# A change to a kernel

A Trainium2 kernel in raw Bass. Each change is traced through the code before it is run; then its result is given, and at the end why.

## The inputs

From the reference program:

~~~python
D_MODEL = 1024
BATCH = 1
SEQ = 512
DEPTH = 2
CHUNK = 64
EPS = 1e-6
D_RNN = 1536
RNN_BLOCKS = 16
BLOCK_W = D_RNN // RNN_BLOCKS
CONV_WIDTH = 4
LRU_C = 8.0
HEAD_DIM = 64
N_Q_HEADS = D_MODEL // HEAD_DIM
N_KV_HEADS = 2
GROUP = N_Q_HEADS // N_KV_HEADS
WINDOW = 128
WINDOW_CHUNKS = WINDOW // CHUNK
KEYS_PER_BLOCK = WINDOW_CHUNKS * CHUNK
NEG_INF = -1e30
D_FF = ((8 * D_MODEL // 3 + 255) // 256) * 256
kernel_name = "yoco_rglru_swa_sink_alibi_sandwich"
_drawn_inputs = setup_inputs
def setup_inputs(seed: int = 0) -> dict:
    key = jax.random.key(seed)
    ks = jax.random.split(key, 24)
    n_a = DEPTH // 2
    n_b = DEPTH - n_a
    f32 = jnp.float32
    nrm = lambda k, shape, fan: jax.random.normal(k, shape, f32) * fan ** -0.5
    gain = lambda k, shape: 1.0 + 0.05 * jax.random.normal(k, shape, f32)
    a0 = jax.random.uniform(ks[9], (n_a, D_RNN), f32, 0.9, 0.999)
    sig = a0 ** (1.0 / LRU_C)
    return {
        "x": jax.random.normal(ks[0], (BATCH, SEQ, D_MODEL), f32),
        "a_w_in": nrm(ks[1], (n_a, D_MODEL, 2 * D_RNN), D_MODEL),
        "a_conv_w": nrm(ks[2], (n_a, CONV_WIDTH, D_RNN), CONV_WIDTH),
        "a_conv_b": 0.01 * jax.random.normal(ks[3], (n_a, D_RNN), f32),
        "a_w_rg": nrm(ks[4], (n_a, RNN_BLOCKS, BLOCK_W, BLOCK_W), BLOCK_W),
        "a_b_rg": 0.01 * jax.random.normal(ks[5], (n_a, RNN_BLOCKS, BLOCK_W), f32),
        "a_w_ig": nrm(ks[6], (n_a, RNN_BLOCKS, BLOCK_W, BLOCK_W), BLOCK_W),
        "a_b_ig": 0.01 * jax.random.normal(ks[7], (n_a, RNN_BLOCKS, BLOCK_W), f32),
        "a_lam": jnp.log(sig / (1.0 - sig)),
        "a_w_out": nrm(ks[8], (n_a, D_RNN, D_MODEL), D_RNN),
        "kv_norm": gain(ks[10], (D_MODEL,)),
        "w_kv": nrm(ks[11], (D_MODEL, 2 * N_KV_HEADS * HEAD_DIM), D_MODEL),
        "b_w_q": nrm(ks[12], (n_b, D_MODEL, N_Q_HEADS * HEAD_DIM), D_MODEL),
        "b_sinks": jax.random.normal(ks[13], (n_b, N_Q_HEADS), f32),
        "b_w_o": nrm(ks[14], (n_b, N_Q_HEADS * HEAD_DIM, D_MODEL), N_Q_HEADS * HEAD_DIM),
        "ffn_w_gu": nrm(ks[15], (DEPTH, D_MODEL, 2 * D_FF), D_MODEL),
        "ffn_w_down": nrm(ks[16], (DEPTH, D_FF, D_MODEL), D_FF),
        "mix_pre": gain(ks[17], (DEPTH, D_MODEL)),
        "mix_post": gain(ks[18], (DEPTH, D_MODEL)),
        "ffn_pre": gain(ks[19], (DEPTH, D_MODEL)),
        "ffn_post": gain(ks[20], (DEPTH, D_MODEL)),
    }
def setup_inputs(seed=0):
    import zlib
    import numpy as np
    out = dict(_drawn_inputs(seed))
    spreads = {}
    factors = {'a_b_rg': 23.658, 'a_b_ig': 8.0}
    for name, (base, spread) in spreads.items():
        noise = np.random.default_rng([zlib.crc32(name.encode()), seed]).standard_normal(out[name].shape)
        drawn = base * np.exp(spread * noise) if base else spread * noise
        out[name] = __import__('jax').numpy.asarray(drawn.astype(out[name].dtype))
    for name, factor in factors.items():
        out[name] = (out[name] * factor).astype(out[name].dtype)
    return out
~~~

## The kernel

This version passes the check below. Parts that the changes do not touch are left out, as marked.

~~~python
import concourse.bass as bass
from concourse import mybir
from contextlib import ExitStack
F32 = mybir.dt.float32
F32R = mybir.dt.float32r
BF16 = mybir.dt.bfloat16
I32 = mybir.dt.int32
ALU = mybir.AluOpType
ACT = mybir.ActivationFunctionType
AX = mybir.AxisListType
P = 128
D, S, R, FF = 1024, 512, 1536, 2816
DC, RC, FC = D // P, R // P, FF // P
TC = S // P
BW = 96
HD, HEADS, CHUNK = 64, 16, 64
EPS = 1e-6
MASKED = 1e33
W_COLS = 1024
# ... lines 20 to 22 left out
T_DN = [T_GU[0] + 2 * FC, 0]
T_KV = T_DN[0] + FC
T_Q = T_KV + 2
T_O = T_Q + DC
T_GU[1] = T_O + DC
T_DN[1] = T_GU[1] + 2 * FC
T_END = T_DN[1] + FC
LAST_K = 4
RI_AT = [0, 256, 640 - 128]
RI_PAIRS = [[0, 1], [0, 1, 2], [1, 2]]
RI_COLS = 896
# ... lines 34 to 45 stand in the diff
    t -= 4
    while t >= 0 and is_gate_tile(t):
        t -= 4
    return t
def dmas_of(t):
    return 2 if T_Q <= t < T_GU[1] else 1
# ... lines 52 to 61 left out
        self.sem, self.n = sem, 0
# ... lines 63 to 66 left out
def trunk(nc, x, a_w_in, a_conv_w, a_conv_b, a_w_rg, a_b_rg, a_w_ig, a_b_ig, a_lam, a_w_out,
          kv_norm, w_kv, b_w_q, b_sinks, b_w_o, ffn_w_gu, ffn_w_down,
          mix_pre, mix_post, ffn_pre, ffn_post, out):
    at = {"top": (nc.sbuf_base + 63) // 64 * 64}
    def sb(name, shape, dt=F32, offset=None):
        n = 2 if dt == BF16 else 4
        for d in shape[1:]:
            n *= d
        if offset is None:
            offset = at["top"]
            at["top"] += (n + 31) // 32 * 32
        at[name] = offset
        return nc.alloc_sbuf_tensor_at(name, shape, dt, offset=offset)
# ... lines 80 to 82 left out
    raw = sb("raw", [P, 4, W_COLS])
    w_hi = sb("w_hi", [P, 4, W_COLS], F32R)
    w_lo = sb("w_lo", [P, 4, W_COLS], F32R)
# ... lines 86 to 90 left out
    ident = sb("ident", [P, P])
# ... lines 92 to 96 left out
    rnn = sb("rnn", [P, R_ROWS])
    half_b = sb("half_b", [P, 2 * RC])
# ... lines 99 to 105 stand in the diff
    U = at["top"]
    y_hi = sb("y_hi", [P, RC, S], F32R)
    y_lo = sb("y_lo", [P, RC, S], F32R)
    xc = sb("xc", [P, 3, S])
    xc_hi = sb("xc_hi", [P, 3, S], F32R)
    xc_lo = sb("xc_lo", [P, 3, S], F32R)
    t_u = sb("t_u", [P, 3, S])
    t_i = sb("t_i", [P, 3, S])
    e_u = sb("e_u", [P, 3, S])
    root01 = sb("root01", [P, 2, S])
    gate = sb("gate", [P, 3, S], F32, at["work"])
    root2 = sb("root2", [P, S], F32, at["work"] + 3 * S * 4)
# ... lines 118 to 125 stand in the diff
    hid_f = sb("hid_f", [P, FC, 2, S], F32, U)
    end_f = at["top"]
# ... lines 128 to 146 stand in the diff
    win_v = a_w_in[0].rearrange("(k p) (g m c) -> p k g m c", p=P, g=2, c=P)
    wout_v = a_w_out[0].rearrange("(k p) n -> k p n", p=P)
# ... lines 149 to 151 left out
    q_v = b_w_q[0].rearrange("(k p) (g m d) -> p k g m d", p=P, g=2, d=HD)
    o_v = b_w_o[0].rearrange("(g m d) n -> g m d n", g=2, d=HD)
# ... lines 154 to 158 left out
    last_tile = [T_OUT + RC - 1, T_DN[0] + FC - 1, T_O + DC - 1, T_DN[1] + FC - 1]
    with ExitStack() as ctx:
        ps = ctx.enter_context(nc.psum_tensor("ps", [P, 8, S], F32))
        def bank(b):
            return ps[:, b, :]
        def acc(t):
# ... lines 165 to 171 stand in the diff
        gain_landed = sem("gain_landed")
        post_landed = sem("post_landed")
# ... lines 174 to 182 left out
        params_ready = sem("params_ready")
# ... lines 184 to 189 left out
        w_hi_ready = sem("w_hi_ready")
        w_lo_ready = sem("w_lo_ready")
        tiles_done = sem("tiles_done")
        acc_ready = sem("acc_ready")
# ... lines 194 to 213 left out
        silu_ready = sem("silu_ready")
        hid_ready = sem("hid_ready")
# ... lines 216 to 222 stand in the diff
        v_ready = sem("v_ready")
        q_read = sem("q_read")
        qhi_ready = sem("qhi_ready")
        qlo_ready = sem("qlo_ready")
        s_ready = sem("s_ready")
        s_read = sem("s_read")
        max_ready = sem("max_ready")
        p_exp = sem("p_exp")
        den_ready = sem("den_ready")
        p0_ready = sem("p0_ready")
        p1_ready = sem("p1_ready")
        pt_ready = sem("pt_ready")
        phi_ready = sem("phi_ready")
        plo_ready = sem("plo_ready")
        o_ready = sem("o_ready")
        ohi_ready = sem("ohi_ready")
        olo_ready = sem("olo_ready")
# ... lines 240 to 245 left out
        def _(sp):
            def raw_free(t):
                if raw_before(t) >= 0:
                    sp.wait_ge(w_lo_ready, raw_before(t) + 1)
            def chunks(t, src):
                raw_free(t)
                dst = raw[:, t % 4, :].rearrange("p (k n) -> p k n", n=P)
                sp.dma_start(dst, src).then_inc(raw_landed[t % 4], 16)
            def rows(t, src):
                raw_free(t)
                sp.dma_start(raw[:, t % 4, :], src).then_inc(raw_landed[t % 4], 16)
            def load_in(t):
                g, p = t // 8, t % 8
                half, m = (1, 3 * g + p) if p < 3 else (0, 3 * g + p - 3)
                chunks(t, win_v[:, :, half, m, :])
            def load_gates(t):
# ... lines 262 to 264 left out
                else:
                    sp.wait_ge(w_lo_ready, t - 8 + 1)
                for b, r0, n, k, p0 in ri_parts:
                    lo = RI_AT[k] + BW * b
                    sp.dma_start(ri_raw[p0:p0 + n, which, lo:lo + BW], rg_v[which][r0:r0 + n, b, g, :])\
                        .then_inc(ri_landed[which], 16)
            def load_gains(b):
                if b == 0:
                    sp.wait_ge(w_lo_ready, T_OUT)
# ... lines 274 to 313 left out
            for m in range(DC):
                t = T_O + m
                raw_free(t)
                for g in range(2):
                    sp.dma_start(raw[HD * g:HD * g + HD, t % 4, :], o_v[g, m, :, :]).then_inc(raw_landed[t % 4], 16)
# ... lines 319 to 326 left out
        def _(pool):
            steps = Count(pool_steps)
            def then(ins):
                pool.wait_ge(pool_steps, steps.inc(ins))
            nc.gpsimd.memset(eps[:, :], EPS)
            nc.gpsimd.memset(ones_row[:, :], 1.0)
            then(nc.gpsimd.memset(ident[:, :], 0.0))
            nc.gpsimd.affine_select(out=ident[:, :], in_=ident[:, :], compare_op=ALU.not_equal, fill=1.0, base=0,
                                    pattern=[[-1, P]], channel_multiplier=1).then_inc(ident_ready, 1)
# ... lines 336 to 342 stand in the diff
                pool.wait_ge(gelu_ready, c + 1)
                pool.wait_ge(state_ready, c + 1)
                nc.gpsimd.tensor_tensor(t_i[:, j, :], t_i[:, j, :], gate[:, j, :], ALU.mult).then_inc(y_ready, 1)
                pool.wait_ge(yhi_ready, c + 1)
                nc.gpsimd.tensor_tensor(y_lo[:, c, :], t_i[:, j, :], y_hi[:, c, :].bitcast(F32), ALU.subtract)\
                    .then_inc(ylo_ready, 1)
            def scale_rows(t):
                pool.wait_ge(raw_landed[t % 4], raw_count(t))
                col = R_KV if t < T_Q else R_Q
# ... lines 352 to 372 stand in the diff
                if t >= T_END:
                    return
                if is_gate_tile(t):
                    which = t % 8 - R_TILE
                    act.wait_ge(ri_landed[which], 96 * (t // 8 + 1))
                elif T_KV <= t < T_O:
                    act.wait_ge(raw_scaled, scaled_index(t) + 1)
                else:
                    act.wait_ge(raw_landed[t % 4], raw_count(t))
                if t >= 4:
                    act.wait_ge(tiles_done, t - 3)
                if is_gate_tile(t):
                    nc.scalar.copy(w_hi[:, t % 4, 0:RI_COLS], ri_raw[:, t % 8 - R_TILE, :]).then_inc(w_hi_ready, 1)
                else:
                    nc.scalar.copy(w_hi[:, t % 4, :], raw[:, t % 4, :]).then_inc(w_hi_ready, 1)
# ... lines 388 to 392 left out
            def x_high(b, t):
                act.wait_ge(turned, TC * (b + 1) + t + 1)
                nc.scalar.copy(x_hi[:, :, t * P:(t + 1) * P], turned_in(t)).then_inc(xhi_ready, 1)
# ... lines 396 to 419 left out
            nc.scalar.activation(sp_t[:, 1, :], sp_t[:, 0, :], ACT.Exp, scale=-1.0).then_inc(lam_exp, 1)
            def tanh_i(g):
                for j in range(3):
                    c = 3 * g + j
                    act.wait_ge(tiles_done, 8 * g + I_TILE + 1)
# ... lines 425 to 498 left out
            def post(b, t):
                act.wait_ge(acc_ready, TC * b + t + 1)
# ... lines 501 to 524 left out
            def ffn(f):
                def silu(n):
                    act.wait_ge(tiles_done, T_GU[f] + 2 * n + 1)
                    nc.scalar.activation(hid_f[:, n, 1, :], bank(2 * n % 8), ACT.Silu).then_inc(silu_ready, 1)
                def hid_high(n):
                    act.wait_ge(hid_ready, FC * f + n + 1)
                    nc.scalar.copy(hid[:, n, 0, :], hid_f[:, n, 1, :]).then_inc(hidhi_ready, 1)
# ... lines 532 to 537 left out
                for k in range(FC - LAST_K):
                    split_hi(T_DN[f] + k + 3)
                    if k == 0:
                        hid_high(FC - 1)
# ... lines 542 to 603 stand in the diff
            for t in range(TC):
                post(3, t)
        @block.vector
        def _(dve):
            v = nc.vector
            steps = Count(dve_steps)
            def then(ins):
                dve.wait_ge(dve_steps, steps.inc(ins))
            def split_lo(t):
                if t >= T_END:
                    return
                dve.wait_ge(w_hi_ready, t + 1)
                if is_gate_tile(t):
                    v.tensor_tensor(w_lo[:, t % 4, 0:RI_COLS], ri_raw[:, t % 8 - R_TILE, :],
                                    w_hi[:, t % 4, 0:RI_COLS].bitcast(F32), ALU.subtract).then_inc(w_lo_ready, 1)
                else:
                    v.tensor_tensor(w_lo[:, t % 4, :], raw[:, t % 4, :], w_hi[:, t % 4, :].bitcast(F32), ALU.subtract)\
                        .then_inc(w_lo_ready, 1)
# ... lines 622 to 630 left out
            def normalise_x(t):
# ... lines 632 to 636 left out
                v.scalar_tensor_tensor(out=work[:, t % 2, :], in0=h[:, t, :], scalar=r, in1=acc(3), op0=ALU.mult,
                                       op1=ALU.mult).then_inc(hn_ready, 1)
# ... lines 639 to 650 left out
            v.tensor_copy(rnn[:, :], ps[:, 3, 0:R_ROWS]).then_inc(rnn_ready, 1)
# ... lines 652 to 657 left out
            def parameters():
# ... lines 659 to 665 left out
                for n in (11, 9, 7, 5, 3, 1):
                    then(v.tensor_tensor(sp_t[:, 0, :], sp_t[:, 0, :], sp_t[:, 2, :], ALU.mult))
                    then(v.tensor_scalar(sp_t[:, 0, :], sp_t[:, 0, :], 1.0 / n, None, ALU.add))
                then(v.tensor_tensor(sp_t[:, 0, :], sp_t[:, 0, :], sp_t[:, 1, :], ALU.mult))
                then(v.tensor_scalar(sp_t[:, 0, :], sp_t[:, 0, :], 2.0, None, ALU.mult))
                then(v.tensor_tensor(sp_t[:, 0, :], sp_t[:, 0, :], sp_t[:, 3, :], ALU.add))
                v.tensor_scalar(sp2[:, :], sp_t[:, 0, :], 2.0, None, ALU.mult)
                v.tensor_scalar(sp4[:, :], sp_t[:, 0, :], -4.0, None, ALU.mult)
                dve.wait_ge(params_landed, 16 * 8)
# ... lines 675 to 685 stand in the diff
                    v.scalar_tensor_tensor(out=t_i[:, j, :], in0=t_i[:, j, :], scalar=1.0, in1=xc[:, j, :],
                                           op0=ALU.add, op1=ALU.mult).then_inc(gated_xc, 1)
            def recurrence(g, j):
                c = 3 * g + j
                dve.wait_ge(roots_ready, c + 1)
                v.scalar_tensor_tensor(out=t_u[:, j, :], in0=e_u[:, j, :], scalar=1.0, in1=t_u[:, j, :],
                                       op0=ALU.add, op1=ALU.mult)
# ... lines 693 to 698 left out
            def conv(g, j):
                c = 3 * g + j
                src = bank((12 * g + j) % 8)
                dve.wait_ge(tiles_done, 8 * g + j + 1)
# ... lines 703 to 707 left out
                for back in (1, 2, 3):
                    tap = R_CONV_W + RC * (3 - back) + c
                    ins = v.scalar_tensor_tensor(out=xc[:, j, back:], in0=src[:, 0:S - back], scalar=rnn[:, tap:tap + 1],
# ... lines 711 to 757 left out
            def after_pre(b, t):
# ... lines 759 to 761 left out
                if b == 1:
                    v.tensor_scalar(work[:, 1, :], h[:, t, :], r, None, ALU.mult).then_inc(hn_ready, 1)
# ... lines 764 to 766 left out
                v.scalar_tensor_tensor(out=work[:, 1, :], in0=h[:, t, :], scalar=r, in1=gpre[:, :], op0=ALU.mult,
                                       op1=ALU.mult).then_inc(hn_ready, 1)
# ... lines 769 to 788 left out
            def ffn(f):
                def gated(n):
                    dve.wait_ge(tiles_done, T_GU[f] + 2 * n + 2)
# ... lines 792 to 804 left out
                for k in range(FC - LAST_K):
                    split_lo(T_DN[f] + k + 3)
                    if k == 0:
                        gated(FC - 1)
                    if k == 1:
# ... lines 810 to 900 stand in the diff
            for t in range(TC):
                after_post(3, t)
        @block.tensor
        def _(pe):
            def products(out_ps, hi_w, lo_w, hi_x, lo_x, first, final):
                nc.tensor.matmul(out_ps, hi_w, hi_x, start=first, stop=False)
                nc.tensor.matmul(out_ps, hi_w, lo_x, start=False, stop=False)
                return nc.tensor.matmul(out_ps, lo_w, hi_x, start=False, stop=final)
            def tile_ready(t):
                pe.wait_ge(w_lo_ready, t + 1)
# ... lines 911 to 916 left out
            def rows(t, tok, hi, lo, first, final):
                for half in range(2):
                    n = slice(half * S, half * S + S)
                    nc.tensor.matmul(bank(2 * tok + half), hi, w_hi[:, t % 4, n], start=first, stop=False)
                    nc.tensor.matmul(bank(2 * tok + half), hi, w_lo[:, t % 4, n], start=False, stop=False)
                for half in range(2):
                    n = slice(half * S, half * S + S)
                    ins = nc.tensor.matmul(bank(2 * tok + half), lo, w_hi[:, t % 4, n], start=False, stop=final)
                return ins
# ... lines 926 to 930 left out
            def token_half(b, i, first_tile, half):
# ... lines 932 to 934 left out
                pe.wait_ge(xlo_ready, TC * (b + 1) + 2 * half + 2)
                ins = columns(t, i, tok=slice(half * S // 2, (half + 1) * S // 2))
                if half == 1:
                    ins.then_inc(tiles_done, 1)
            def down(b, first_tile, n_tiles, hi, lo, order, bank_free, k_ready):
                for k in range(n_tiles - LAST_K):
                    tile_ready(first_tile + k)
                    k_ready(k)
                    for t in order:
                        if k == 0:
                            bank_free(t)
                        tok = slice(t * P, (t + 1) * P)
                        ins = rows(first_tile + k, t, hi(k)[:, tok], lo(k)[:, tok], k == 0, False)
                    ins.then_inc(tiles_done, 1)
            def drain(b, t, ks, first_tile, n_tiles, hi, lo, k_ready):
                tok = slice(t * P, (t + 1) * P)
                for k in ks:
# ... lines 952 to 955 left out
                    if t == TC - 1:
                        ins.then_inc(tiles_done, 1)
# ... lines 958 to 1005 left out
            def gate_bank_free(n, g):
# ... lines 1007 to 1012 left out
                before, j = (n - 8) // 12, (n - 8) % 12
                sem_of = [conv_ready, gelu_ready, tr_ready, ti_ready][j // 3]
                pe.wait_ge(sem_of, 3 * before + j % 3 + 1)
            def block_gates(g, which):
# ... lines 1017 to 1020 left out
                for m in range(3):
                    n = 12 * g + 6 + 3 * which + m
                    gate_bank_free(n, g)
                    ks = RI_PAIRS[m]
# ... lines 1025 to 1028 left out
                ins.then_inc(tiles_done, 1)
            for g in range(4):
                for p in range(6):
# ... lines 1032 to 1035 left out
                    columns(8 * g + p, (12 * g + p) % 8).then_inc(tiles_done, 1)
# ... lines 1037 to 1050 left out
            def ffn(f):
                token_half(2 * f, 3, T_GU[f], 1)
                for n in range(2, FC):
                    if n >= 4:
                        pe.wait_ge(hid_ready, FC * f + n - 3)
                    for u in range(2):
                        t = T_GU[f] + 2 * n + u
                        tile_ready(t)
                        columns(t, 2 * n % 8 + u).then_inc(tiles_done, 1)
# ... lines 1060 to 1062 left out
                def hid_ready_for(k):
                    pe.wait_ge(hidlo_ready, FC * f + k + 1)
                args = (T_DN[f], FC, lambda k: hid[:, k, 0, :], lambda k: hid[:, k, 1, :])
# ... lines 1066 to 1152 stand in the diff
        "w_kv", "b_w_q", "b_sinks", "b_w_o", "ffn_w_gu", "ffn_w_down", "mix_pre", "mix_post", "ffn_pre", "ffn_post"]
def kernel(**inputs):
# ... lines 1155 to 1167 left out
~~~

## The check

Each version is built for the chip and then run in the instruction-level simulator with its race detector on. The run must end, and the outputs must be finite and agree with the reference within bounds. A version can fail by a data race, a semaphore race, a deadlock, NaN or inf, wrong values, a read of memory that it has not written, or a refusal by the build. The simulator fills memory that was never written with NaN and refuses most reads of bytes that still belong to an earlier tile.

## Change 1, to the kernel above

~~~diff
--- before.py
+++ after.py
@@ -34,12 +34,9 @@
 R_TILE, I_TILE = 6, 7
 R_CONV_W, R_CONV_B, R_BRG, R_BIG, R_LAM, R_KV, R_Q, R_ROWS = 0, 48, 60, 72, 84, 96, 104, 112
 PAIRS_H = HEADS // 2
-STEPS = range(-1, PAIRS_H + 2)
-Q_BANK = [2, 3, 4, 5, 5, 5, 5, 5]
-Q_PARTS = [range(0, 2), range(2, 4), range(4, 6), range(6, 8)]
-def o_half(m, j):
-    pair, half = (m - 2, 1) if j == 1 else (m - 1, 0) if j == 3 else (-1, 0)
-    return (pair, half) if 0 <= pair < PAIRS_H else None
+WIN = 3 * CHUNK
+STEPS = range(-1, PAIRS_H)
+Q_BANK = [2, 3] + [2] * 6
 def is_gate_tile(t):
     return t < T_OUT and t % 8 >= R_TILE
 def raw_before(t):
@@ -99,7 +96,7 @@
     sp2 = sb("sp2", [P, RC])
     sp4 = sb("sp4", [P, RC])
     sp_t = sb("sp_t", [P, 4, RC])
-    dist = sb("dist", [P, 3 * CHUNK])
+    dist = sb("dist", [P, 3, WIN])
     slopes = sb("slopes", [P, HEADS])
     sinks_in = sb("sinks_in", [P, HEADS])
     sinks = sb("sinks", [P, DC, TC, 2])
@@ -118,8 +115,8 @@
     root = [root01[:, 0, :], root01[:, 1, :], root2[:, :]]
     end_a = at["top"]
     r_rows = sb("r_rows", [P, P], F32, at["e_u"])
-    dist_i = sb("dist_i", [P, 3 * CHUNK], I32, at["e_u"] + 4 * P)
-    dist_n = sb("dist_n", [P, 3 * CHUNK], F32, at["e_u"] + 8 * P)
+    dist_i = sb("dist_i", [P, WIN], I32, at["e_u"] + 4 * P)
+    dist_n = sb("dist_n", [P, WIN], F32, at["e_u"] + 8 * P)
     gain_row = sb("gain_row", [1, D], F32, at["y_lo"])
     at["top"] = U
     hid = sb("hid", [P, FC, 2, S], F32R)
@@ -128,19 +125,16 @@
     at["top"] = U
     o_hi = sb("o_hi", [P, DC, S], F32R)
     o_lo = sb("o_lo", [P, DC, S], F32R)
-    q = sb("q", [P, 2, S])
     q_hi = sb("q_hi", [P, 2, S], F32R)
     q_lo = sb("q_lo", [P, 2, S], F32R)
-    v_sb = sb("v_sb", [P, S])
-    k_hi = sb("k_hi", [P, S], F32R)
-    k_lo = sb("k_lo", [P, S], F32R)
-    v_hi = sb("v_hi", [P, TC, P], F32R)
-    v_lo = sb("v_lo", [P, TC, P], F32R)
-    va_hi = sb("va_hi", [P, TC, P], F32R)
-    va_lo = sb("va_lo", [P, TC, P], F32R)
-    s_sb = sb("s_sb", [P, 2, TC, 2, 3 * CHUNK])
-    p_hi = sb("p_hi", [P, 2, 4 * P], F32R)
-    p_lo = sb("p_lo", [P, 2, 4 * P], F32R)
+    k_hi = sb("k_hi", [P, CHUNK + S], F32R)
+    k_lo = sb("k_lo", [P, CHUNK + S], F32R)
+    v_diag = sb("v_diag", [P, 2 * TC, 2, CHUNK])
+    v_hi = sb("v_hi", [P, 2 * TC, P], F32R)
+    v_lo = sb("v_lo", [P, 2 * TC, P], F32R)
+    s_sb = sb("s_sb", [P, 2, TC, 3, 2, CHUNK])
+    p_hi = sb("p_hi", [P, 2, TC, P], F32R)
+    p_lo = sb("p_lo", [P, 2, TC, P], F32R)
     sm = sb("sm", [P, 2, 6, 2 * TC])
     end_b = at["top"]
     assert max(end_a, end_f, end_b) <= nc.sbuf_usable_end, (end_a, end_f, end_b, nc.sbuf_usable_end)
@@ -165,7 +159,8 @@
             return ps[:, 2 * t:2 * t + 2, :].rearrange("p b n -> p (b n)")
         def turned_in(t):
             return ps[:, 2 * t:2 * t + 2, :].rearrange("p b (k n) -> p (b k) n", n=P)
-        o_ps = ps[:, 6:8, :].rearrange("p b (j g n) -> p (b j) g n", g=2, n=P)
+        def turned_v(half):
+            return bank(half).rearrange("p (c n) -> p c n", n=P)
         def sem(name):
             return ctx.enter_context(nc.semaphore(name))
         x_landed = [sem(f"x_landed{c}") for c in range(TC)]
@@ -216,7 +211,9 @@
         hidhi_ready = sem("hidhi_ready")
         hidlo_ready = sem("hidlo_ready")
         dve_steps = sem("dve_steps")
-        v_read = sem("v_read")
+        kpad_ready = sem("kpad_ready")
+        klo_ready = sem("klo_ready")
+        vdiag_ready = sem("vdiag_ready")
         khi_ready = sem("khi_ready")
         v_turned = sem("v_turned")
         vhi_ready = sem("vhi_ready")
@@ -336,7 +333,7 @@
             nc.gpsimd.memset(ri_raw[:, :, :], 0.0).then_inc(zero_ready, 1)
             for n in range(HEADS):
                 nc.gpsimd.memset(slopes[:, n:n + 1], -(2.0 ** (-8.0 * (n + 1) / HEADS)))
-            nc.gpsimd.iota(dist_i[:, :], pattern=[[-1, 3 * CHUNK]], base=CHUNK, channel_multiplier=1)\
+            nc.gpsimd.iota(dist_i[:, :], pattern=[[-1, WIN]], base=CHUNK, channel_multiplier=1)\
                 .then_inc(consts_ready, 1)
             for c in range(RC):
                 j = c % 3
@@ -352,21 +349,26 @@
                 tile = raw[:, t % 4, :].rearrange("p (k n) -> p k n", n=P)
                 gains = rnn[:, col:col + DC].rearrange("p (k o) -> p k o", o=1).broadcast_to([P, DC, P])
                 nc.gpsimd.tensor_tensor(tile, tile, gains, ALU.mult).then_inc(raw_scaled, 1)
-            for t in range(T_KV, T_Q + 4):
+            def split_lo(t):
+                pool.wait_ge(w_hi_ready, t + 1)
+                nc.gpsimd.tensor_tensor(w_lo[:, t % 4, :], raw[:, t % 4, :], w_hi[:, t % 4, :].bitcast(F32),
+                                        ALU.subtract).then_inc(w_lo_ready, 1)
+            for t in range(T_KV, T_Q + 2):
                 scale_rows(t)
-            for m in STEPS:
-                if 2 <= m + 2 < PAIRS_H:
-                    pool.wait_ge(qhi_ready, m + 3)
-                    nc.gpsimd.tensor_tensor(q_lo[:, m % 2, :], q[:, m % 2, :], q_hi[:, m % 2, :].bitcast(F32),
-                                            ALU.subtract).then_inc(qlo_ready, 1)
-                if m + 4 < PAIRS_H + 3:
-                    t = T_Q + m + 4
-                    pool.wait_ge(w_lo_ready, t)
-                    pool.wait_ge(w_hi_ready, t + 1)
-                    nc.gpsimd.tensor_tensor(w_lo[:, t % 4, :], raw[:, t % 4, :], w_hi[:, t % 4, :].bitcast(F32),
-                                            ALU.subtract).then_inc(w_lo_ready, 1)
-                if m + 5 < PAIRS_H:
-                    scale_rows(T_Q + m + 5)
+            pool.wait_ge(acc_ready, 2 * TC)
+            nc.gpsimd.memset(v_diag[:, :, :, :], 0.0)
+            nc.gpsimd.memset(k_hi[:, 0:CHUNK].bitcast(F32), 0.0)
+            nc.gpsimd.memset(k_lo[:, 0:CHUNK].bitcast(F32), 0.0).then_inc(kpad_ready, 1)
+            scale_rows(T_Q + 2)
+            scale_rows(T_Q + 3)
+            pool.wait_ge(w_lo_ready, T_Q + 2)
+            split_lo(T_Q + 2)
+            split_lo(T_Q + 3)
+            scale_rows(T_Q + 4)
+            for t in range(T_Q + 4, T_O + 4):
+                split_lo(t)
+                if t + 1 < T_O:
+                    scale_rows(t + 1)
         @block.scalar
         def _(act):
             def split_hi(t):
@@ -542,62 +544,66 @@
             ffn(0)
             boundary(1)
             act.wait_ge(tiles_done, T_KV + 1)
-            nc.scalar.copy(k_hi[:, :], bank(0)).then_inc(khi_ready, 1)
+            act.wait_ge(kpad_ready, 1)
+            nc.scalar.mul(k_hi[:, CHUNK:], bank(0), HD ** -0.5).then_inc(khi_ready, 1)
             split_hi(T_Q + 2)
-            act.wait_ge(v_turned, 1)
-            nc.scalar.copy(v_hi[:, :, :], bank(6).rearrange("p (j n) -> p j n", n=P)).then_inc(vhi_ready, 1)
-            nc.scalar.copy(va_hi[0:HD, 1:TC, :], ps[0:HD, 7, P:S].rearrange("p (j n) -> p j n", n=P))\
-                .then_inc(vhi_ready, 1)
             def q_high(m):
-                act.wait_ge(q_read, m + 1)
-                nc.scalar.copy(q_hi[:, m % 2, :], q[:, m % 2, :]).then_inc(qhi_ready, 1)
+                act.wait_ge(tiles_done, T_Q + m + 1)
+                if m >= 2:
+                    act.wait_ge(s_ready, 2 * (m - 2) + 2)
+                nc.scalar.copy(q_hi[:, m % 2, :], bank(Q_BANK[m])).then_inc(qhi_ready, 1)
+            q_high(0)
+            split_hi(T_Q + 3)
+            for half in range(2):
+                act.wait_ge(v_turned, half + 1)
+                nc.scalar.copy(v_hi[:, 4 * half:4 * half + 4, :], turned_v(half)).then_inc(vhi_ready, 1)
+            q_high(1)
             def exponentials(m, js):
                 if js[0] == 0:
                     act.wait_ge(max_ready, m + 1)
                 for j in js:
-                    c0 = CHUNK if j == 0 else 0
                     for g in range(2):
                         n = 2 * j + g
-                        nc.scalar.activation(s_sb[:, m % 2, j, g, c0:], s_sb[:, m % 2, j, g, c0:], ACT.Exp,
+                        nc.scalar.activation(s_sb[:, m % 2, j, :, g, :], s_sb[:, m % 2, j, :, g, :], ACT.Exp,
                                              bias=sm[:, m % 2, 1, n:n + 1], accum_out=sm[:, m % 2, 3, n:n + 1])
                 if js[-1] == TC - 1:
                     nc.scalar.activation(sm[:, m % 2, 4, :], sm[:, m % 2, 2, :], ACT.Exp).then_inc(p_exp, 1)
-            def p_high(n):
-                act.wait_ge(pt_ready, n + 1)
-                if n % TC > 0:
-                    nc.scalar.copy(p_hi[0:HD, n % 2, 2 * P:], ps[0:HD, 2 + n % 2, 2 * P:])
-                nc.scalar.copy(p_hi[:, n % 2, 0:2 * P], ps[:, 2 + n % 2, 0:2 * P]).then_inc(phi_ready, 1)
-            def o_high(m, half):
-                act.wait_ge(o_ready, 2 * m + half + 1)
-                js = slice(2 * half, 2 * half + 2)
-                for g in range(2):
-                    rows = slice(HD * g, HD * g + HD)
-                    ins = nc.scalar.copy(o_hi[rows, m, :].rearrange("p (j n) -> p j n", n=P)[:, js, :],
-                                         o_ps[rows, js, g, :])
-                ins.then_inc(ohi_ready, 1)
-            q_high(0)
-            q_high(1)
+            def divided(m):
+                act.wait_ge(den_ready, m + 1)
+                for j in range(TC):
+                    n = 2 * j + 1
+                    ins = nc.scalar.mul(s_sb[:, m % 2, j, :, 1, :], s_sb[:, m % 2, j, :, 1, :], sm[:, m % 2, 5, n:n + 1])
+                ins.then_inc(p1_ready, 1)
+            def p_high(m, odd):
+                act.wait_ge(pt_ready, 2 * m + odd + 1)
+                n = 4 * P - odd * CHUNK
+                nc.scalar.copy(p_hi[:, odd, :, :].rearrange("p c n -> p (c n)")[:, 0:n], ps[:, odd, 0:n])\
+                    .then_inc(phi_ready, 1)
+            def o_high(m):
+                act.wait_ge(o_ready, m + 1)
+                nc.scalar.copy(o_hi[:, m, :], bank(3)).then_inc(ohi_ready, 1)
             for m in STEPS:
-                for j in range(TC):
-                    if 0 <= TC * m + j - 4 < TC * PAIRS_H:
-                        p_high(TC * m + j - 4)
-                    if j == 0 and 2 <= m + 2 < PAIRS_H:
-                        q_high(m + 2)
-                    if j == 0 and m + 4 < PAIRS_H + 3:
-                        split_hi(T_Q + m + 4)
-                    if j in (1, 2) and 0 <= m < PAIRS_H:
-                        exponentials(m, range(2 * j - 2, 2 * j))
-                    if j == 3 and 0 <= m < PAIRS_H:
-                        act.wait_ge(den_ready, m + 1)
-                        for n in range(TC):
-                            c0 = CHUNK if n == 0 else 0
-                            ins = nc.scalar.mul(s_sb[:, m % 2, n, 1, c0:], s_sb[:, m % 2, n, 1, c0:],
-                                                sm[:, m % 2, 5, 2 * n + 1:2 * n + 2])
-                        ins.then_inc(p1_ready, 1)
-                    if o_half(m, j):
-                        o_high(*o_half(m, j))
-            for k in range(DC - LAST_K):
-                split_hi(T_O + k + 3)
+                if m >= 1:
+                    o_high(m - 1)
+                if m >= 0:
+                    divided(m)
+                if m + 5 <= 9:
+                    split_hi(T_Q + m + 5)
+                if m == 5:
+                    split_hi(T_O + 2)
+                    split_hi(T_O + 3)
+                if m >= 0:
+                    p_high(m, 0)
+                    p_high(m, 1)
+                if m + 1 < PAIRS_H:
+                    exponentials(m + 1, [0, 1])
+                if m + 3 < PAIRS_H:
+                    q_high(m + 3)
+                if m + 1 < PAIRS_H:
+                    exponentials(m + 1, [2, 3])
+            o_high(PAIRS_H - 1)
+            for t in range(T_O + 4, T_O + DC - 1):
+                split_hi(t)
             boundary(2)
             ffn(1)
             split_hi(T_END - 1)
@@ -675,11 +681,14 @@
                 for j in range(TC):
                     v.tensor_copy(sinks[:, :, j, :], sinks_in[:, :].rearrange("p (g m) -> p m g", g=2))
                 dve.wait_ge(consts_ready, 1)
-                then(v.tensor_copy(dist[:, :], dist_i[:, :]))
-                then(v.tensor_scalar(dist_n[:, :], dist[:, :], -1.0, None, ALU.mult))
-                then(v.tensor_tensor(dist[:, :], dist[:, :], dist_n[:, :], ALU.max))
-                v.memset(dist[0:CHUNK, 2 * CHUNK:3 * CHUNK], MASKED)
-                v.memset(dist[CHUNK:P, 0:CHUNK], MASKED).then_inc(params_ready, 1)
+                then(v.tensor_copy(dist[:, 1, :], dist_i[:, :]))
+                then(v.tensor_scalar(dist_n[:, :], dist[:, 1, :], -1.0, None, ALU.mult))
+                then(v.tensor_tensor(dist[:, 1, :], dist[:, 1, :], dist_n[:, :], ALU.max))
+                v.memset(dist[0:CHUNK, 1, 2 * CHUNK:], MASKED)
+                then(v.memset(dist[CHUNK:P, 1, 0:CHUNK], MASKED))
+                v.tensor_copy(dist[:, 0, :], dist[:, 1, :])
+                then(v.tensor_copy(dist[:, 2, :], dist[:, 1, :]))
+                v.memset(dist[:, 0, 0:CHUNK], MASKED).then_inc(params_ready, 1)
             def with_gate(g):
                 for j in range(3):
                     dve.wait_ge(ti_ready, 3 * g + j + 1)
@@ -810,91 +819,81 @@
                         hid_low(FC - 1)
             ffn(0)
             boundary(1)
+            dve.wait_ge(khi_ready, 1)
+            v.scalar_tensor_tensor(out=k_lo[:, CHUNK:], in0=bank(0), scalar=HD ** -0.5, in1=k_hi[:, CHUNK:].bitcast(F32),
+                                   op0=ALU.mult, op1=ALU.subtract).then_inc(klo_ready, 1)
             dve.wait_ge(tiles_done, T_KV + 2)
-            v.tensor_copy(v_sb[:, :], bank(1)).then_inc(v_read, 1)
-            dve.wait_ge(khi_ready, 1)
-            v.tensor_tensor(k_lo[:, :], bank(0), k_hi[:, :].bitcast(F32), ALU.subtract)
-            split_lo(T_Q + 2)
-            def q_in(m):
-                dve.wait_ge(tiles_done, T_Q + m + 1)
-                v.tensor_scalar(q[:, m % 2, :], bank(Q_BANK[m]), HD ** -0.5, None, ALU.mult).then_inc(q_read, 1)
+            for g in range(2):
+                head = slice(HD * g, HD * g + HD)
+                ins = v.tensor_copy(v_diag[head, :, g, :], ps[head, 1, :].rearrange("p (c n) -> p c n", n=CHUNK))
+            ins.then_inc(vdiag_ready, 1)
             def q_low(m):
                 dve.wait_ge(qhi_ready, m + 1)
-                v.tensor_tensor(q_lo[:, m % 2, :], q[:, m % 2, :], q_hi[:, m % 2, :].bitcast(F32), ALU.subtract)\
+                v.tensor_tensor(q_lo[:, m % 2, :], bank(Q_BANK[m]), q_hi[:, m % 2, :].bitcast(F32), ALU.subtract)\
                     .then_inc(qlo_ready, 1)
-            dve.wait_ge(vhi_ready, 2)
-            v.tensor_tensor(v_lo[:, :, :], bank(6).rearrange("p (j n) -> p j n", n=P), v_hi[:, :, :].bitcast(F32),
-                            ALU.subtract)
-            v.tensor_tensor(va_lo[0:HD, 1:TC, :], ps[0:HD, 7, P:S].rearrange("p (j n) -> p j n", n=P),
-                            va_hi[0:HD, 1:TC, :].bitcast(F32), ALU.subtract).then_inc(v_ready, 1)
-            for b in range(2):
-                then(v.memset(s_sb[:, b, 0, :, 0:CHUNK], -1e30))
-            def biased(m, j):
-                dve.wait_ge(s_ready, TC * m + j + 1)
-                c0 = CHUNK if j == 0 else 0
+            q_low(0)
+            for half in range(2):
+                dve.wait_ge(vhi_ready, half + 1)
+                v.tensor_tensor(v_lo[:, 4 * half:4 * half + 4, :], turned_v(half),
+                                v_hi[:, 4 * half:4 * half + 4, :].bitcast(F32), ALU.subtract).then_inc(v_ready, 1)
+            q_low(1)
+            def biased(m, pair):
+                dve.wait_ge(s_ready, 2 * m + pair + 1)
+                js = slice(2 * pair, 2 * pair + 2)
                 for g in range(2):
                     head = m + PAIRS_H * g
-                    ins = v.scalar_tensor_tensor(out=s_sb[:, m % 2, j, g, c0:], in0=dist[:, c0:],
-                                                 scalar=slopes[:, head:head + 1], in1=ps[:, g, c0:3 * CHUNK],
+                    src = ps[:, 4 + 2 * pair + g, 0:2 * WIN].rearrange("p (c w) -> p c w", w=CHUNK)
+                    into = s_sb[:, m % 2, js, :, :, :].rearrange("p j c g w -> p (j c) g w")[:, :, g, :]
+                    away = dist[:, pair:pair + 2, :].rearrange("p j (c w) -> p (j c) w", w=CHUNK)
+                    ins = v.scalar_tensor_tensor(out=into, in0=away, scalar=slopes[:, head:head + 1], in1=src,
                                                  op0=ALU.mult, op1=ALU.add)
                 ins.then_inc(s_read, 1)
             def row_max(m):
                 b = m % 2
-                dve.wait_ge(s_read, TC * (m + 1))
-                then(v.tensor_reduce(sm[:, b, 0, :], s_sb[:, b, :, :, :].rearrange("p j g w -> p (j g) w"), AX.X, ALU.max))
+                dve.wait_ge(s_read, 2 * (m + 1))
+                then(v.tensor_reduce(sm[:, b, 0, :].rearrange("p (j g) -> p j g", g=2),
+                                     s_sb[:, b, :, :, :, :].rearrange("p j c g w -> p j g c w"), AX.XY, ALU.max))
                 sink = sinks[:, m, :, :].rearrange("p j g -> p (j g)")
                 then(v.tensor_tensor(sm[:, b, 0, :], sm[:, b, 0, :], sink, ALU.max))
                 v.tensor_scalar(sm[:, b, 1, :], sm[:, b, 0, :], -1.0, None, ALU.mult)
                 v.tensor_tensor(sm[:, b, 2, :], sink, sm[:, b, 0, :], ALU.subtract).then_inc(max_ready, 1)
-            def normalise(m):
+            def divided(m):
                 b = m % 2
                 dve.wait_ge(p_exp, m + 1)
                 then(v.tensor_tensor(sm[:, b, 5, :], sm[:, b, 3, :], sm[:, b, 4, :], ALU.add))
                 v.reciprocal(sm[:, b, 5, :], sm[:, b, 5, :]).then_inc(den_ready, 1)
                 dve.wait_ge(den_ready, m + 1)
-                for n in range(TC):
-                    c0 = CHUNK if n == 0 else 0
-                    ins = v.tensor_scalar(s_sb[:, b, n, 0, c0:], s_sb[:, b, n, 0, c0:], sm[:, b, 5, 2 * n:2 * n + 1],
-                                          None, ALU.mult)
+                for j in range(TC):
+                    ins = v.tensor_scalar(s_sb[:, b, j, :, 0, :], s_sb[:, b, j, :, 0, :], sm[:, b, 5, 2 * j:2 * j + 1], None,
+                                          ALU.mult)
                 ins.then_inc(p0_ready, 1)
-            def p_low(n):
-                dve.wait_ge(phi_ready, n + 1)
-                b = 2 + n % 2
-                if n % TC > 0:
-                    v.tensor_tensor(p_lo[0:HD, n % 2, 2 * P:], ps[0:HD, b, 2 * P:], p_hi[0:HD, n % 2, 2 * P:].bitcast(F32),
-                                    ALU.subtract)
-                v.tensor_tensor(p_lo[:, n % 2, 0:2 * P], ps[:, b, 0:2 * P], p_hi[:, n % 2, 0:2 * P].bitcast(F32),
-                                ALU.subtract).then_inc(plo_ready, 1)
-            def o_low(m, half):
-                dve.wait_ge(ohi_ready, 2 * m + half + 1)
-                js = slice(2 * half, 2 * half + 2)
-                for g in range(2):
-                    rows = slice(HD * g, HD * g + HD)
-                    lo = o_lo[rows, m, :].rearrange("p (j n) -> p j n", n=P)[:, js, :]
-                    hi = o_hi[rows, m, :].rearrange("p (j n) -> p j n", n=P)[:, js, :]
-                    ins = v.tensor_tensor(lo, o_ps[rows, js, g, :], hi.bitcast(F32), ALU.subtract)
-                ins.then_inc(olo_ready, 1)
-            q_in(0)
-            q_in(1)
-            q_low(0)
-            q_low(1)
+            def p_low(m, odd):
+                dve.wait_ge(phi_ready, 2 * m + odd + 1)
+                n = 4 * P - odd * CHUNK
+                v.tensor_tensor(p_lo[:, odd, :, :].rearrange("p c n -> p (c n)")[:, 0:n], ps[:, odd, 0:n],
+                                p_hi[:, odd, :, :].rearrange("p c n -> p (c n)")[:, 0:n].bitcast(F32), ALU.subtract)\
+                    .then_inc(plo_ready, 1)
+            def o_low(m):
+                dve.wait_ge(ohi_ready, m + 1)
+                v.tensor_tensor(o_lo[:, m, :], bank(3), o_hi[:, m, :].bitcast(F32), ALU.subtract).then_inc(olo_ready, 1)
             for m in STEPS:
-                for j in range(TC):
-                    if j == 0 and 2 <= m + 2 < PAIRS_H:
-                        q_in(m + 2)
-                    if j == 3 and 0 <= m < PAIRS_H:
-                        normalise(m)
-                    if m + 1 < PAIRS_H:
-                        biased(m + 1, j)
-                    if 0 <= TC * m + j - 4 < TC * PAIRS_H:
-                        p_low(TC * m + j - 4)
-                    if j == 0 and 0 <= m < PAIRS_H:
-                        row_max(m)
-                    if o_half(m, j):
-                        o_low(*o_half(m, j))
-            dve.wait_ge(w_lo_ready, T_O + 3)
-            for k in range(DC - LAST_K):
-                split_lo(T_O + k + 3)
+                if m >= 0:
+                    divided(m)
+                if m >= 1:
+                    o_low(m - 1)
+                if m + 1 < PAIRS_H:
+                    biased(m + 1, 0)
+                    biased(m + 1, 1)
+                    row_max(m + 1)
+                if m >= 0:
+                    p_low(m, 0)
+                    p_low(m, 1)
+                if m + 3 < PAIRS_H:
+                    q_low(m + 3)
+            o_low(PAIRS_H - 1)
+            dve.wait_ge(w_lo_ready, T_O + 4)
+            for t in range(T_O + 4, T_O + DC - 1):
+                split_lo(t)
             boundary(2)
             ffn(1)
             split_lo(T_END - 1)
@@ -1066,87 +1065,105 @@
                 down(2 * f + 1, *args, [2, 3, 0, 1], gu_bank_free, hid_ready_for)
                 boundary(2 * f + 1, *args, hid_ready_for)
             ffn(0)
-            pe.wait_ge(v_read, 1)
-            for j in range(TC):
-                ins = nc.tensor.transpose(ps[:, 6, j * P:(j + 1) * P], v_sb[:, j * P:(j + 1) * P], ident[:, :])
-            for j in range(1, TC):
-                ins = nc.tensor.transpose(ps[0:HD, 7, j * P:(j + 1) * P], v_sb[:, j * P - HD:j * P], ident[:, :])
-            ins.then_inc(v_turned, 1)
+            pe.wait_ge(vdiag_ready, 1)
+            pe.wait_ge(klo_ready, 1)
+            for half in range(2):
+                for c in range(4):
+                    src = v_diag[:, 4 * half + c, :, :].rearrange("p g n -> p (g n)")
+                    ins = nc.tensor.transpose(turned_v(half)[:, c, :], src, ident[:, :])
+                ins.then_inc(v_turned, 1)
             token_half(1, 3, T_KV, 1)
-            def q_chunk(m, ks):
+            def scores(m):
+                pe.wait_ge(qlo_ready, m + 1)
+                if m > 0:
+                    pe.wait_ge(s_read, 2 * m)
+                for pair in range(2):
+                    for j in (2 * pair, 2 * pair + 1):
+                        qs, keys = slice(j * P, (j + 1) * P), slice(j * P, j * P + WIN)
+                        for n, (a, k) in enumerate(((q_hi, k_hi), (q_hi, k_lo), (q_lo, k_hi))):
+                            for g in range(2):
+                                head = slice(HD * g, HD * g + HD)
+                                into = ps[:, 4 + 2 * pair + g, (j % 2) * WIN:(j % 2) * WIN + WIN]
+                                ins = nc.tensor.matmul(into, a[head, m % 2, qs], k[head, keys], start=n == 0, stop=n == 2)
+                    ins.then_inc(s_ready, 1)
+            def queries(m, ks):
                 if ks[0] == 0:
                     tile_ready(T_Q + m)
-                    if m >= 4:
-                        pe.wait_ge(q_read, m)
+                    pe.wait_ge(qlo_ready, 1 if m == 2 else m)
                 ins = columns(T_Q + m, Q_BANK[m], ks)
                 if ks[-1] == DC - 1:
                     ins.then_inc(tiles_done, 1)
-            def scores(m, j):
-                if j == 0:
-                    pe.wait_ge(qlo_ready, m + 1)
-                if m > 0 or j > 0:
-                    pe.wait_ge(s_read, TC * m + j)
-                c0 = CHUNK if j == 0 else 0
-                keys = slice(j * P - CHUNK + c0, j * P + P)
-                for g in range(2):
-                    head = slice(HD * g, HD * g + HD)
-                    qs = slice(j * P, (j + 1) * P)
-                    ins = products(ps[:, g, c0:3 * CHUNK], q_hi[head, m % 2, qs], q_lo[head, m % 2, qs],
-                                   k_hi[head, keys], k_lo[head, keys], True, True)
-                ins.then_inc(s_ready, 1)
-            def turn_p(n):
-                m, j, b = n // TC, n % TC, n // TC % 2
-                if j == 0:
-                    pe.wait_ge(p0_ready, m + 1)
-                    pe.wait_ge(p1_ready, m + 1)
-                if n >= 2:
-                    pe.wait_ge(plo_ready, n - 1)
-                into = bank(2 + n % 2)
-                for g in range(2):
-                    ins = nc.tensor.transpose(into[:, g * P:(g + 1) * P], s_sb[:, b, j, g, CHUNK:3 * CHUNK], ident[:, :])
-                if j > 0:
-                    for g in range(2):
-                        ins = nc.tensor.transpose(into[0:HD, (2 + g) * P:(3 + g) * P], s_sb[:, b, j, g, 0:CHUNK],
-                                                  ident[:, :])
+            def turn_p(m):
+                b = m % 2
+                pe.wait_ge(p0_ready, m + 1)
+                pe.wait_ge(p1_ready, m + 1)
+                if m > 0:
+                    pe.wait_ge(plo_ready, 2 * m)
+                else:
+                    pe.wait_ge(v_ready, 2)
+                def turn_part(c, rows, j, part):
+                    n = rows.stop - rows.start
+                    col = (c // 2) * P + (CHUNK if n == CHUNK and rows.start == 0 else 0)
+                    src = s_sb[rows, b, j, part, :, :].rearrange("p g w -> p (g w)")
+                    return nc.tensor.transpose(ps[:, c % 2, col:col + n], src, ident[rows, rows])
+                for j in range(TC):
+                    ins = turn_part(2 * j, slice(0, P), j, 1)
                 ins.then_inc(pt_ready, 1)
-            def values(n):
-                m, j = n // TC, n % TC
-                pe.wait_ge(plo_ready, n + 1)
-                if m > 0 and j % 2 == 0:
-                    pe.wait_ge(olo_ready, 2 * m - 1 + j // 2)
-                o = o_ps[:, j, :, :].rearrange("p g n -> p (g n)")
-                both, before = slice(0, 2 * P), slice(2 * P, 4 * P)
-                ins = products(o, v_hi[:, j, :], v_lo[:, j, :], p_hi[:, n % 2, both], p_lo[:, n % 2, both], True, j == 0)
-                if j > 0:
-                    ins = products(o, va_hi[0:HD, j, :], va_lo[0:HD, j, :], p_hi[0:HD, n % 2, before],
-                                   p_lo[0:HD, n % 2, before], False, True)
-                if j % 2:
-                    ins.then_inc(o_ready, 1)
-            q_chunk(2, range(DC))
-            pe.wait_ge(v_ready, 1)
+                for j in range(TC):
+                    if j > 0:
+                        turn_part(2 * j - 1, slice(0, CHUNK), j, 0)
+                    ins = turn_part(2 * j + 1, slice(CHUNK, P), j, 2)
+                ins.then_inc(pt_ready, 1)
+            def values(m):
+                if m > 0:
+                    pe.wait_ge(olo_ready, m)
+                for odd in range(2):
+                    pe.wait_ge(plo_ready, 2 * m + odd + 1)
+                    for i in range(TC):
+                        c = 2 * i + odd
+                        n = min(P, S - c * CHUNK)
+                        into = ps[:, 3, c * CHUNK:c * CHUNK + n]
+                        nc.tensor.matmul(into, v_hi[:, c, :], p_hi[:, odd, i, 0:n], start=not odd, stop=False,
+                                         skip_group_check=True)
+                        nc.tensor.matmul(into, v_hi[:, c, :], p_lo[:, odd, i, 0:n], start=False, stop=False,
+                                         skip_group_check=True)
+                        ins = nc.tensor.matmul(into, v_lo[:, c, :], p_hi[:, odd, i, 0:n], start=False, stop=bool(odd),
+                                               skip_group_check=True)
+                ins.then_inc(o_ready, 1)
+            def o_rows(k, t):
+                tok = slice(t * P, (t + 1) * P)
+                return rows(T_O + k, t, o_hi[:, k, tok], o_lo[:, k, tok], k == 0, False)
             for m in STEPS:
-                for j in range(TC):
-                    if 0 <= TC * m + j - 4 < TC * PAIRS_H:
-                        turn_p(TC * m + j - 4)
-                    if m + 1 < PAIRS_H:
-                        scores(m + 1, j)
-                    if 3 <= m + 3 < PAIRS_H:
-                        q_chunk(m + 3, Q_PARTS[j])
-                    if 0 <= TC * m + j - 5 < TC * PAIRS_H:
-                        values(TC * m + j - 5)
-            def attention_bank_free(t):
-                if t == 0:
-                    pe.wait_ge(s_read, TC * PAIRS_H)
-                elif t == 2:
-                    pe.wait_ge(q_read, PAIRS_H)
-                elif t == 1:
-                    pe.wait_ge(plo_ready, TC * PAIRS_H)
-                else:
-                    pe.wait_ge(olo_ready, 2 * PAIRS_H)
+                if m + 1 < PAIRS_H:
+                    scores(m + 1)
+                if m + 3 < PAIRS_H:
+                    queries(m + 3, range(0, 5))
+                    if m < 0:
+                        queries(m + 3, range(5, DC))
+                if m >= 0:
+                    turn_p(m)
+                    if m + 3 < PAIRS_H:
+                        queries(m + 3, range(5, DC))
+                    if m == PAIRS_H - 2:
+                        tile_ready(T_O + 3)
+                        pe.wait_ge(s_read, 2 * PAIRS_H)
+                        pe.wait_ge(olo_ready, 4)
+                        for k in range(DC - LAST_K):
+                            o_rows(k, 2)
+                    values(m)
+                    if m == PAIRS_H - 2:
+                        for k in range(DC - LAST_K):
+                            o_rows(k, 3)
             def o_ready_for(k):
-                pe.wait_ge(olo_ready, 2 * k + 2)
+                pe.wait_ge(olo_ready, k + 1)
             o_args = (T_O, DC, lambda k: o_hi[:, k, :], lambda k: o_lo[:, k, :])
-            down(2, *o_args, [0, 2, 1, 3], attention_bank_free, o_ready_for)
+            for k in range(0, DC - LAST_K, 2):
+                o_rows(k, 0)
+                o_rows(k + 1, 0)
+                if k == 0:
+                    o_ready_for(DC - 1)
+                o_rows(k, 1).then_inc(tiles_done, 1)
+                o_rows(k + 1, 1).then_inc(tiles_done, 1)
             boundary(2, *o_args, o_ready_for)
             ffn(1)
 _INS = ["x", "a_w_in", "a_conv_w", "a_conv_b", "a_w_rg", "a_b_rg", "a_w_ig", "a_b_ig", "a_lam", "a_w_out", "kv_norm",
~~~

### Trace

1. Hunks in diff order.
- Constants: `WIN` = 192, `STEPS` = -1..7, `Q_BANK` = [2,3,2,2,2,2,2,2].
- `dist` becomes [P,3,192]; `dist_i` and `dist_n` keep their size.
- Buffers: `q`, `v_sb`, `va_*` go; `k_hi`/`k_lo` gain a 64-column pad; `v_diag`, block-diagonal `v_hi`/`v_lo`, `s_sb` as (j, part, g, w), `p_hi`/`p_lo` as [P,2,TC,P].
- `turned_v` on banks 0 and 1; semaphores `kpad_ready`, `klo_ready`, `vdiag_ready`.
- Pool: memsets after `acc_ready`, row scaling, and all `split_lo` from T_Q+2 to T_O+3.
- ACT and DVE: scaled K, Q split from PSUM, new softmax, P and O splits.
- PE: V transposes, scores in banks 4 to 7, queries in 2, P in 0 and 1, O in 3, early `o_rows`.

2. Space. From U the attention set needs 32768 (o) + 8192 (q) + 4608 (k) + 4096 (`v_diag`) + 8192 (v) + 12288 (`s_sb`) + 8192 (p) + 384 = 78720 bytes. `hid` alone needs 22·2·512·4 = 90112, so `end_b` is not the maximum. U moves by 1536 bytes for `dist`. The persistent total cannot be formed because its declarations are left out.

3. Does the shared `w_lo_ready` stay ordered? Pool waits `w_lo_ready, T_Q + 2` before its first split, so DVE's earlier increments are in. Pool then covers T_Q+2 to T_O+3, and DVE waits `w_lo_ready, T_O + 4` before T_O+4..T_O+6. ACT issues T_Q+2 and T_Q+3; steps -1..4 give T_Q+4..T_O+1; step 5 gives T_O+2 and T_O+3. `split_hi(T_O+3)` needs `tiles_done` T_Q+8, met by `queries(7)` at PE step 4. This closes.

4. Memory reuse by Pool. `v_diag` and the pads overlie `hid`. `pool.wait_ge(acc_ready, 2 * TC)` is 8, the full count through boundary 1, whose products are the last PE reads of `hid`. ACT waits `kpad_ready` before writing `k_hi[:, CHUNK:]`, and DVE reaches `v_diag` after `khi_ready`. Ordered. Pads are zeroed as `bitcast(F32)` and read as F32R; the Trainium skill does not say whether a build objects, so a small doubt remains.

5. V path. Bank 0 is free once `klo_ready` arrives, bank 1 once `vdiag_ready` arrives, and PE waits on both. A transposed chunk has rows (g, key) and columns (g, d) with zeros off the diagonal. That agrees with P transposed to rows (g, key). `v_hi` is read by PE only after `v_ready` 2.

6. Scores. For j=3 the padded keys are 384:576, which is exactly 64+512. Head g uses bank 4+2·pair+g, columns 0:192 then 192:384. The second j's start clears bits only after the first j's three products have ended, so it harms nothing. Data in columns 0:192 stays. Banks 4 to 7 were last used by the turned x, and `token_half(1, 3, T_KV, 1)` waits `xlo_ready` 12. Closed.

7. Bias and softmax. The `into`, `away` and `src` operands are all [P,6,64]; pair 0 uses `dist` 0,1 and pair 1 uses 1,2. Masked part 0 of `dist[:, 0]` covers the pad of j=0. The smallest masked bias is about 1e33/256, so the exponential gives 0. `row_max` has four free dims, j, g, c, w, which fits the four step/count pairs. `biased(m+1)` overwrites the buffer read by `turn_p(m-1)`; the `s_ready` of `scores(m+1)` comes after those transposes in PE order, and matmuls complete in order by the TensorE page. Closed.

8. Deadlock walk. Step -1: PE does `scores(0)` and `queries(2)` complete; DVE does bias, max, `q_low(2)`; ACT does exponentials and `q_high(2)`. Step 0: `queries(3)` waits `qlo_ready` 3, already supplied; `turn_p(0)` waits p0/p1, then queries finish and `q_high(3)` can go. Step 4 repeats the pattern with `queries(7)` waiting `qlo_ready` 7. Step 7: `values(7)` waits `olo_ready` 7, supplied by `o_low(6)` ahead of `p_low(7)`. No cycle.

9. P transposes. Even chunks fill bank 0 columns 0:512. Odd chunks fill bank 1: c=1 at 0:64 (rows 64:128, part 2) and 64:128 (rows 0:64 of j=1, part 0), up to c=7 at 384:448. Layout is complete. Can these collide on PE itself? `turn_part(2 * j - 1, slice(0, CHUNK), j, 0)` and `turn_part(2 * j + 1, slice(CHUNK, P), j, 2)` are K=64 instructions on different row groups writing the same bank 1 on all quadrants, with no wait between. The Trainium skill, on the PSUM page, says TensorE writes from different row tiles of one tiling mode into one bank × quadrant collide. This is a real hazard; whether the check's detector models PE against PE is not shown.

10. O accumulation, with real numbers. For `odd`=0: c=0 starts on columns 0:128, c=2 on 128:256, c=4 on 256:384, c=6 on 384:512, each with `start=not odd` = True. All are in bank 3 and all four quadrants. What does each start clear? The Trainium skill's PSUM page says that a first matmul clears the written bits of the whole 2 KiB bank on the quadrants it writes, while data stays. So after c=6 only columns 384:512 have bits set.

11. Then `odd`=1, `start=False`. c=1 targets 64:192, where bits are clear: its first product, `v_hi`·`p_hi`, overwrites the finished even sums instead of adding. Its next two products add onto that. c=3 does the same on 192:320. c=5 targets 320:448: it overwrites 320:384 and adds on 384:448. c=7 adds on 448:512. Queries 64 to 383 therefore lose the contribution of their even key chunk, about half the attended keys. `skip_group_check=True` silences the group check and changes no bit.

12. Does anything restore the bits or sums? ACT and DVE only read bank 3 between groups, and they could not set bits anyway. The loop is identical for every m, so all 16 heads are affected. The passing code never met this: its `values` finished j even (all products) before starting j odd in the same bank.

13. Remaining places. At step 6 `o_rows(k, 2)` uses banks 4 and 5 after `s_read` 16 and `olo_ready` 4, covering k=0..3; t=3 uses 6 and 7. The later t=1 rows in banks 2 and 3 follow `olo_ready` 8. Sound.

14. Weighing. Steps 10 and 11 are certain on every schedule: bank-wide clears make the odd products overwrite. The result is finite but wrong in 320 of 512 tokens of the attention output, far above rounding. The row-tile collision of step 9 would come earlier in time, but only if the detector models it; the pad dtype doubt is weaker. Forecast: wrong values.

Verdict before the run: it gives wrong values (chance of passing: 7 in 100).

### Result

The version failed with a data race.

~~~text
PsumBankConflict: PSUM bank conflict (core 0): PE WRITE(ps) and the earlier PE WRITE(ps) both use PSUM bank 1, partitions 0-31, and nothing orders them: the earlier instruction is PE instruction #3175 and engine PE is only synchronized with PE instructions through #3131. PSUM collision: two Tensor Engine matmuls from different row tiles (stationary operands at SBUF partitions 64 and 0, tiling mode 64x128) write the same PSUM bank quadrant (partitions 0-127 and 0-127) without ordering. The PE array runs different row tiles of one tiling mode concurrently; on trn2 this is NRT error 1004 (PSUM_COLLISION) at 4 or more fp32 columns per matmul and silently wrong sums at 1-2 columns.
Prior Instruction I-6838 :  PE Matmult out=[dt.float32@ps_set+512:[[4096, 128], [1, 64]]] in=[dt.float32@ident_60_set+8256:[[128, 64], [1, 64]], dt.float32@s_sb_101_set+196864:[[3072, 64], [1, 128]]] start_tensor_calc=True stop_tensor_calc=True is_transpose=True tile_size=(64, 128) tile_position=(64, 0) 
Current Instruction I-6839 :  PE Matmult out=[dt.float32@ps_set+576:[[4096, 128], [1, 64]]] in=[dt.float32@ident_60_set:[[128, 64], [1, 64]], dt.float32@s_sb_101_set+384:[[3072, 64], [1, 128]]] start_tensor_calc=True stop_tensor_calc=True is_transpose=True tile_size=(64, 128) tile_position=(0, 0) 
~~~

## Trying a fix

Step 9 found it: instructions I-6838 and I-6839 are `turn_part` at partitions 64 and 0, unordered in bank 1. One PE semaphore wait between both row tiles can order them; banks 0 to 7 are all taken. Steps 10 and 11 need bank 3 started once.

~~~diff
--- before.py
+++ after.py
@@ -217,4 +217,5 @@
         khi_ready = sem("khi_ready")
         v_turned = sem("v_turned")
+        upper_turned = sem("upper_turned")
         vhi_ready = sem("vhi_ready")
         v_ready = sem("v_ready")
@@ -1111,7 +1112,9 @@
                 ins.then_inc(pt_ready, 1)
                 for j in range(TC):
-                    if j > 0:
-                        turn_part(2 * j - 1, slice(0, CHUNK), j, 0)
                     ins = turn_part(2 * j + 1, slice(CHUNK, P), j, 2)
+                ins.then_inc(upper_turned, 1)
+                pe.wait_ge(upper_turned, m + 1)
+                for j in range(1, TC):
+                    ins = turn_part(2 * j - 1, slice(0, CHUNK), j, 0)
                 ins.then_inc(pt_ready, 1)
             def values(m):
@@ -1124,5 +1127,5 @@
                         n = min(P, S - c * CHUNK)
                         into = ps[:, 3, c * CHUNK:c * CHUNK + n]
-                        nc.tensor.matmul(into, v_hi[:, c, :], p_hi[:, odd, i, 0:n], start=not odd, stop=False,
+                        nc.tensor.matmul(into, v_hi[:, c, :], p_hi[:, odd, i, 0:n], start=c == 0, stop=False,
                                          skip_group_check=True)
                         nc.tensor.matmul(into, v_hi[:, c, :], p_lo[:, odd, i, 0:n], start=False, stop=False,
~~~

The four upper-row transposes finish before the three lower-row ones start, and `plo_ready` already orders successive pairs in bank 1. With `start=c == 0`, the other even chunks overwrite where bits are clear and the odd chunks add where they are set. The new semaphore rises once per pair, on the last upper-row transpose ahead of PE's own wait, and only PE waits on it, so no cycle arises. The remaining risks are the semaphore total, partly in left-out lines, and a later hidden fault. Chance of passing: 84 in 100.

The patched version passed the check.

The run confirms that the check passes with both repairs; neither was tested alone, and the version was not run on a chip. The semaphore repair cures the collision: three lower-row transposes now start after the four upper-row ones complete. It gives up only their overlap in bank 1, which was never allowed. No run showed the sums that `start=not odd` would have given, so that hunk rests on the bank-wide clear.

## Why change 1 failed

The rule that decides is in the message and on the PSUM page that step 9 names: different row tiles of one tiling mode may not write one bank and quadrant at once, and software must order them. Before the change, `turn_p` transposed all 128 query rows with `ident[:, :]`, so it had no second row tile. On a chip the 64 fp32 columns exceed the four at which error 1004 is reported (this kernel on a chip: not run).

The trace in hindsight. Step 9 quoted the two colliding lines and the right rule, then left the matter open with "whether the check's detector models PE against PE is not shown". Step 14 ranked it below the wrong sums on that ground. The check's own text has a race detector and counts a data race as a failure, though it does not name PSUM bank conflicts; the run reported this one as a data race. `turn_p(m)` precedes `values(m)`, so the collision is met first.

Steps 10 and 11 hold by the PSUM page: `start=not odd` clears bank 3 four times, so 320 queries lose a chunk. The failing run stopped earlier, so that outcome was not seen. In the patched version only c=0 clears, and later chunks overwrite or add as needed. The doubt of step 4 about the pads is settled: the patched version keeps those memsets and passed.

The score matmuls also use two row tiles but keep each head in its own bank.

To carry over. When a change cuts TensorE operands into partition halves or quarters, list the row tile and PSUM bank of each neighbouring instruction. Two writes from different row tiles of one tiling mode into one bank and quadrant must be ordered by a semaphore wait, which may also run through another engine, or by an explicit drain, although both are on the same engine; or they can go to separate banks or be brought to one row tile.
